# A change to a kernel

A Trainium2 kernel in Tile. Each change is traced through the code before it is run; then its result is given, and at the end why.

## The inputs

From the reference program:

~~~python
D_MODEL = 1024
BATCH = 1
SEQ = 2048
DEPTH = 2
DEC_BATCH = 8
DEC_SEQ = 8
PAST_LEN = 4096
PAGE_SIZE = 128
N_A = DEPTH // 2
N_B = DEPTH - N_A
D_RNN = D_MODEL
N_RNN_BLOCKS = 8
RNN_BLOCK = D_RNN // N_RNN_BLOCKS
CONV_W = 4
RGLRU_C = 8.0
N_HEADS = 16
HEAD_DIM = D_MODEL // N_HEADS
D_ATTN = N_HEADS * HEAD_DIM
Q_BLOCK = 128
EPS = 1e-6
kernel_name = "hawk_fox_yoco_step"
_drawn_inputs = setup_inputs
def setup_inputs(seed: int = 0) -> dict:
    key = jax.random.key(seed)
    ks = list(jax.random.split(key, 32))
    f32 = jnp.float32
    n_pages = PAST_LEN // PAGE_SIZE
    n_used = DEC_BATCH * n_pages
    n_pool = n_used + n_used // 4
    nrm = lambda k, s, sc: jax.random.normal(k, s, f32) * sc
    x_prompt = nrm(ks[0], (BATCH, SEQ, D_MODEL), 1.0)
    x_sample = nrm(ks[1], (DEC_BATCH, DEC_SEQ, D_MODEL), 1.0)
    b_f = jax.random.uniform(ks[2], (N_HEADS,), f32, 1.0, 6.0)
    cache_k = nrm(ks[3], (n_pool, PAGE_SIZE, N_HEADS, HEAD_DIM), 1.0)
    cache_v = nrm(ks[4], (n_pool, PAGE_SIZE, N_HEADS, HEAD_DIM), 1.0)
    cache_logf = jax.nn.log_sigmoid(nrm(ks[5], (n_pool, PAGE_SIZE, N_HEADS), 1.0) + b_f)
    state_rnn = nrm(ks[6], (N_A, DEC_BATCH, D_RNN), 0.5)
    state_conv = nrm(ks[7], (N_A, DEC_BATCH, CONV_W - 1, D_RNN), 1.0)
    page_table = jax.random.permutation(ks[8], n_pool)[:n_used].reshape(DEC_BATCH, n_pages).astype(jnp.int32)
    p_lam = jax.random.uniform(ks[9], (N_A, D_RNN), f32, 0.9, 0.999)
    return {
        "x_prompt": x_prompt,
        "x_sample": x_sample,
        "cache_k": cache_k,
        "cache_v": cache_v,
        "cache_logf": cache_logf,
        "state_rnn": state_rnn,
        "state_conv": state_conv,
        "page_table": page_table,
        "a_pre_norm": 1.0 + nrm(ks[10], (N_A, D_MODEL), 0.05),
        "a_post_norm": 1.0 + nrm(ks[11], (N_A, D_MODEL), 0.05),
        "a_w_in": nrm(ks[12], (N_A, D_MODEL, 2 * D_RNN), D_MODEL ** -0.5),
        "a_conv_w": nrm(ks[13], (N_A, CONV_W, D_RNN), CONV_W ** -0.5),
        "a_conv_b": nrm(ks[14], (N_A, D_RNN), 0.02),
        "a_w_ga": nrm(ks[15], (N_A, N_RNN_BLOCKS, RNN_BLOCK, RNN_BLOCK), RNN_BLOCK ** -0.5),
        "a_b_ga": nrm(ks[16], (N_A, D_RNN), 0.1),
        "a_w_gx": nrm(ks[17], (N_A, N_RNN_BLOCKS, RNN_BLOCK, RNN_BLOCK), RNN_BLOCK ** -0.5),
        "a_b_gx": nrm(ks[18], (N_A, D_RNN), 0.1),
        "a_lambda": jnp.log(p_lam) - jnp.log1p(-p_lam),
        "a_w_out": nrm(ks[19], (N_A, D_RNN, D_MODEL), D_RNN ** -0.5),
        "kv_norm": 1.0 + nrm(ks[20], (D_MODEL,), 0.05),
        "w_kv": nrm(ks[21], (D_MODEL, 2 * D_ATTN + N_HEADS), D_MODEL ** -0.5),
        "b_f": b_f,
        "b_pre_norm": 1.0 + nrm(ks[22], (N_B, D_MODEL), 0.05),
        "b_post_norm": 1.0 + nrm(ks[23], (N_B, D_MODEL), 0.05),
        "b_w_in": nrm(ks[24], (N_B, D_MODEL, 2 * D_ATTN), D_MODEL ** -0.5),
        "b_w_out": nrm(ks[25], (N_B, D_ATTN, D_MODEL), D_ATTN ** -0.5),
    }
def setup_inputs(seed=0):
    import zlib
    import numpy as np
    out = dict(_drawn_inputs(seed))
    spreads = {}
    factors = {}
    for name, (base, spread) in spreads.items():
        noise = np.random.default_rng([zlib.crc32(name.encode()), seed]).standard_normal(out[name].shape)
        drawn = base * np.exp(spread * noise) if base else spread * noise
        out[name] = __import__('jax').numpy.asarray(drawn.astype(out[name].dtype))
    for name, factor in factors.items():
        out[name] = (out[name] * factor).astype(out[name].dtype)
    return out
~~~

## The kernel

This version passes the check below. Parts that the changes do not touch are left out, as marked.

~~~python
from contextlib import ExitStack
from functools import partial
from itertools import islice
import concourse.bass as bass
import concourse.tile as tile
from concourse import mybir
from concourse.bass import ds
from concourse.masks import make_identity
from concourse._compat import with_exitstack
F32 = mybir.dt.float32
F32R = mybir.dt.float32r
I32 = mybir.dt.int32
# ... lines 13 to 17 left out
P = 128
D = 1024
KB = 8
SEQ = 2048
# ... lines 22 to 29 left out
WC = 256 + H
# ... lines 31 to 53 left out
class Turns:
    def __init__(self, nc, pattern):
        table = {"V": nc.vector, "G": nc.gpsimd, "A": nc.scalar}
        self.engines = [table[c] for c in pattern]
        self.i = 0
# ... lines 59 to 63 left out
ORDER = mybir.DependencyInfo(mybir.DependencyClass.NoSync, mybir.DependencyReason.DATA)
def f(ap):
    return ap.bitcast(F32)
@with_exitstack
def tile_hawk_fox(
    ctx: ExitStack,
    tc: tile.TileContext,
    x_prompt, x_sample, cache_k, cache_v, cache_logf, state_rnn, state_conv, page_table,
    a_pre_norm, a_post_norm, a_w_in, a_conv_w, a_conv_b, a_w_ga, a_b_ga, a_w_gx, a_b_gx,
    a_lambda, a_w_out, kv_norm, w_kv, b_f, b_pre_norm, b_post_norm, b_w_in, b_w_out,
    y_p, y_s, k_p, v_p, logf_p, rnn_p, conv_p, k_s, v_s, logf_s, rnn_s, conv_s,
):
    nc = tc.nc
    V, A, G, T, S = nc.vector, nc.scalar, nc.gpsimd, nc.tensor, nc.sync
    def cp(eng, out, in_):
        if eng is A:
            A.copy(out, in_)
        elif eng is G:
            G.tensor_scalar(out, in_, 1.0, 0.0, op0=ALU.mult, op1=ALU.add)
        else:
            V.tensor_copy(out, in_)
    def tt(eng, out, a, b, op):
        eng.tensor_tensor(out, a, b, op=op)
    place = {}
# ... lines 88 to 93 stand in the diff
        first = mms[0]().ins
        for d in after:
# ... lines 96 to 104 stand in the diff
    yp_flat = y_p.rearrange("o t d -> (o t) d")
    ks_flat = k_s.rearrange("b q h d -> (b q) (h d)")
    kp_flat = k_p.rearrange("o t h d -> (o t) (h d)")
    vs_flat = v_s.rearrange("b q h d -> (b q) (h d)")
    vp_flat = v_p.rearrange("o t h d -> (o t) (h d)")
    lfs_flat = logf_s.rearrange("b q h -> (b q) h")
    lfp_flat = logf_p.rearrange("o t h -> (o t) h")
    class SC:
        def __init__(self, i, t0, n, width):
            self.i, self.t0 = i, t0
            self.samp = NSAMP if i == 0 else 0
            self.cols = self.samp + n
            self.g0 = 0 if i == 0 else NSAMP + t0
            ng = -(-self.cols // width)
            nt = n // P
            edges = [0] + [self.samp + P * (nt * j // ng if i == 0 else -(-nt * j // ng)) for j in range(1, ng + 1)]
            self.groups = [(lo, hi - lo) for lo, hi in zip(edges, edges[1:])]
            self.mh = max(w for _, w in self.groups)
            self.tiles = [(0, NSAMP, True, 0)] if i == 0 else []
            self.tiles += [(self.samp + j, P, False, t0 + j) for j in range(0, n, P)]
    def super_chunks(sizes, width):
        assert sum(sizes) == SEQ
        return [SC(i, sum(sizes[:i]), n, width) for i, n in enumerate(sizes)]
    sca, scb = super_chunks(CHUNKS_A, 384), super_chunks(CHUNKS_B, 512)
# ... lines 129 to 131 left out
    for s in sca:
        s.oh, s.ol = ({c0: dt_(f"o{x}{s.i}_{c0}", [D, C]) for c0, C in s.groups} for x in "hl")
# ... lines 134 to 174 left out
    psum = {}
    def mmp(name="mm"):
        return psum["mm"].tile([P, 512], F32, name=name, tag="mm", bufs=4)
    def tpp(name="tp"):
        return psum["mm"].tile([P, 512], F32, name=name, tag="tp", bufs=2)
    small = ctx.enter_context(tc.tile_pool(name="small", bufs=4))
    def rsqrt(ss, m, scale, post=None, w=1):
# ... lines 182 to 184 left out
        for it in range(3):
# ... lines 186 to 191 left out
            if it == 2 and post is not None:
# ... lines 193 to 212 left out
    psum["mm"] = banks(lin, "mm0", 6)
    def prologue():
        with tc.tile_pool(name="pro", bufs=1, side="right") as pro:
# ... lines 216 to 227 left out
            for k in range(KB):
                T.transpose(tp[:, k * 43:(k + 1) * 43], rows[:, k * P:(k + 1) * P], ident[:43, :43])
# ... lines 230 to 244 left out
    def cache_sums(pro):
# ... lines 246 to 251 left out
        for b4 in range(2):
# ... lines 253 to 264 left out
            T.matmul(pre_ps[:, :H], lst[:, :], tot[:, :], start=True, stop=True)
# ... lines 266 to 281 left out
    class Later:
        def __init__(self):
            self.t, self.q = 0, []
        def after(self, d, fn):
            self.q.append((self.t + d, fn))
        def tick(self):
            self.t += 1
            due = [fn for t, fn in self.q if t <= self.t]
            self.q = [e for e in self.q if e[0] > self.t]
            for fn in due:
                fn()
        def flush(self):
            while self.q:
# ... lines 295 to 299 left out
    def mm3(ps, lh, ll, rh, rl, nk):
        for k in range(nk):
            T.matmul(ps, lh(k), rh(k), start=(k == 0), stop=False)
            T.matmul(ps, lh(k), rl(k), start=False, stop=False)
            T.matmul(ps, ll(k), rh(k), start=False, stop=(k == nk - 1))
    stage, wkeep = ExitStack(), ExitStack()
    wpool = {"st": sbuf(stage, "stage", "right"), "ns": 3}
    wkept = sbuf(wkeep, "slots")
    wslots = [(wkept, 0), (wkept, 1), (wkept, 2), (wpool["st"], 3)]
    def wtile(k):
        pool, i = wslots.pop(0)
        wslots.append((pool, i))
# ... lines 312 to 314 left out
    class Weights:
        def __init__(self, parts, g=None):
            self.parts, self.g = parts, g
            self.st, self.t = [], []
        def fetch(self):
# ... lines 320 to 325 left out
            self.st.append(st)
        def split(self):
            kh = len(self.t)
            wh, wl, st = (t[:, :, :self.w] for t in (*wtile(4), self.st[kh]))
            if self.g is None:
# ... lines 331 to 337 left out
            self.t.append((wh, wl))
        def ready(self):
            while len(self.t) < 2:
# ... lines 341 to 344 left out
        def h(self, lo, hi):
            return lambda k: self.t[k // 4][0][:, k % 4, lo:hi]
        def l(self, lo, hi):
            return lambda k: self.t[k // 4][1][:, k % 4, lo:hi]
    class Feed:
        def __init__(self, todo):
            self.todo = [Weights(*a) for a in todo]
        def fetch(self):
            free = wpool["ns"] - sum(len(w.st) - len(w.t) for w in self.todo)
            for w in self.todo:
                while free > 0 and len(w.st) < 2:
                    w.fetch()
                    free -= 1
        def split(self):
            w = self.todo[0] if self.todo else None
            if w and len(w.t) < len(w.st):
                w.split()
        def take(self):
            return self.todo.pop(0).ready()
    class Out:
        def __init__(self, src, slots):
            self.src, self.slots = src, slots
            self.raw, self.t = [], []
        def place(self, pool):
            self.pool = pool
            return self
        def fetch(self):
            j, q = divmod(len(self.raw), 4)
            if j < 2:
                raw = wpool["st"].tile([P, 4 * WC], F32, name="wst", tag="wst", bufs=wpool["ns"])[:, :1024].rearrange("p (k m) -> p k m", k=2)
                S.dma_start(raw[:, :, :], self.src[q * 256:(q + 1) * 256, j * 512:(j + 1) * 512].rearrange("(k p) m -> p k m", p=P))
                self.raw.append(raw)
        def split(self, n):
            while len(self.t) < n:
                i = len(self.t)
                if i < self.slots:
# ... lines 381 to 383 left out
                raw = self.raw[i]
                cp(A, wh, raw[:, :, :])
                tt(V, wl, raw[:, :, :], f(wh), ALU.subtract)
                self.t.append((wh, wl))
# ... lines 388 to 393 left out
    def alloc_groups(pool, s, lo, hi):
        return [alloc_x(pool, s.groups[g][1], g) for g in range(lo, hi)]
# ... lines 396 to 403 left out
    def turn(xt, m, xh, xl, col):
        for q in range(2):
            ps = tpp("tps")
            for k in range(4):
                T.transpose(ps[:, k * P:k * P + m], xt[:m, (q * 4 + k) * P:(q * 4 + k + 1) * P], ident[:m, :m])
            view = ps[:, :].rearrange("p (k t) -> p k t", k=4)[:, :, :m]
            evac_pair(xh[:, q * 4:q * 4 + 4, col:col + m], xl[:, q * 4:q * 4 + 4, col:col + m], view)
    class Norm0:
        def __init__(self, s, pool):
            self.s, self.pool = s, pool
            self.apreB = pool.tile([P, D], F32, name="apreB")
            self.xts, self.n = [], 0
            self.load(0)
            S.dma_start(self.apreB[:, :], a_pre_norm.broadcast_to([P, D]))
            for i in range(1, A0_BUFS):
                self.load(i)
        def load(self, i):
            if i < len(self.s.tiles):
# ... lines 422 to 424 left out
                self.xts.append(xt)
        def norm(self, n):
            todo = list(range(self.n, min(self.n + n, len(self.s.tiles))))
            self.n += len(todo)
            if not todo:
                return todo
            parts = small.tile([P, 2, 4], F32, name="sq8", tag="sq8")
            if self.s.tiles[todo[0]][2]:
                G.memset(parts[:, :, 0:1], 1.0)
            for k, i in enumerate(todo):
# ... lines 435 to 440 left out
            w = len(todo)
            tt(V, ss[:, :w], parts[:, 0, :w], parts[:, 1, :w], ALU.add)
            r = rsqrt(ss[:, :w], P, 1.0 / D, w=w)
            for k, i in enumerate(todo):
                m, xt = self.s.tiles[i][1], self.xts[i]
                V.scalar_tensor_tensor(xt[:m, :], xt[:m, :], r[:m, k:k + 1], self.apreB[:m, :], op0=ALU.mult, op1=ALU.mult)
            return todo
        def turned(self, xs, todo):
            while todo:
                for i in todo:
                    col, m, samp, tok = self.s.tiles[i]
                    g = max(g for g, (lo, _) in enumerate(self.s.groups) if lo <= col)
# ... lines 453 to 455 left out
                todo = self.norm(2)
                yield done
    def phase_a1(s, xs, a0, covered, feed, wk, out, then, begin):
        mh = s.mh
        sm = s.samp
        def front(n, c0, C, ups, us, up, W):
# ... lines 462 to 476 left out
            if s is sca[-1] and c0 == s.groups[-1][0]:
# ... lines 478 to 504 left out
        def scan(n, c0, C, a, w, ti, tg):
# ... lines 506 to 516 left out
            if s is sca[-1] and c0 == s.groups[-1][0]:
# ... lines 518 to 529 left out
        def decayed(tr, ti):
            n, c0, C, uc, uh, ul, tg, gh, gl = pend
            a, w = decay(n, c0, C, uc, tr, ti)
            ready.append((n, c0, C, a, w, ti, tg))
            if n == KB - 1:
                A.activation(w, w, AF.Sqrt, scale=0.25)
                scans.append(ready.pop())
            elif len(ready) == len(s.groups):
                w = ws.pop(n)
# ... lines 539 to 541 left out
        for n in range(KB):
# ... lines 543 to 550 left out
            for gi, (c0, C) in enumerate(s.groups):
                while covered < c0 + C:
# ... lines 553 to 579 left out
                if scans:
                    scan(*scans.pop(0))
# ... lines 582 to 594 left out
        scan(*scans.pop(0))
# ... lines 596 to 598 left out
        while scans:
            scan(*scans.pop(0))
    def states(s, pool):
        for st, cnt, done in ((st_s, 32, s.i == 0), (st_p, 4, s is sca[-1])):
            if not done:
                continue
            for j in range(2):
# ... lines 606 to 608 left out
                for k in range(4):
                    T.transpose(ps[:cnt, k * P:(k + 1) * P], st[:, j * 4 + k, :], ident[:, :])
# ... lines 611 to 617 left out
    def phase_a2(s, out, pool, put):
        lds, yps = {}, {}
        def load(i):
# ... lines 621 to 625 left out
            c0 = max(lo for lo, _ in s.groups if lo <= col)
            for lo, hi in ((0, 4), (4, KB)) if i < 2 else ((0, KB),):
                for t, d in ((oh, s.oh[c0]), (ol, s.ol[c0])):
                    S.dma_start(f(t[:, lo:hi, :m]), d[lo * P:hi * P, col - c0:col - c0 + m].rearrange("(k p) t -> p k t", p=P))
# ... lines 630 to 671 left out
        later.after(5, lambda: states(s, pool))
        for n, (i, j) in enumerate(jobs):
# ... lines 674 to 677 left out
            if j == 1:
                post(i)
                load(i + 2)
                later.after(3, lambda i=i: finish(i))
            yield 24 * 216
    def logf(s, pool):
# ... lines 684 to 698 left out
        for g0 in range(0, len(pts), 4):
            grp = pts[g0:g0 + 4]
            ps = tpp("lt")
            for j, (i, (col, m, samp, tok)) in enumerate(grp):
                T.transpose(ps[:H, j * P:(j + 1) * P], lf[:, i, :], ident[:, :])
# ... lines 704 to 720 left out
    def phase_b(s, x, feed, nk, early, order):
        def part(t, k, c0, n):
            return t[:, k, c0:c0 + n] if t.shape[1] == KB else t[:, c0 // P:(c0 + n) // P, k, :]
        xh, xl = (partial(part, t) for t in x)
        sm, nt = s.samp, len(s.tiles)
        with ExitStack() as es:
# ... lines 727 to 731 left out
            def keys(grp, cc, fb):
                w = len(grp) * P
                ps = tpp("kt")
                for j, (kf, tok) in enumerate(grp):
                    T.transpose(ps[:, j * P:(j + 1) * P], kf[:, fb * P:(fb + 1) * P], ident[:, :])
# ... lines 737 to 743 left out
            def token_major(kind, cc):
# ... lines 745 to 749 left out
                for i, (col, m, samp, tok) in enumerate(s.tiles):
# ... lines 751 to 765 left out
                    elif isk:
                        kfs.append((kf, tok))
                        if len(kfs) == 4 or i == nt - 1:
                            for fb in range(2):
                                later.after(2 + fb, lambda grp=kfs, cc=cc, fb=fb: keys(grp, cc, fb))
# ... lines 771 to 782 left out
            def feature_major(kind, cc):
                W = feed.take()
                for fb in range(2):
                    r = cc * 2 + fb
                    for c0, nn in s.groups:
# ... lines 788 to 807 left out
                        else:
# ... lines 809 to 811 left out
                            (A if s is scb[-1] and cc == 3 else S).dma_start(sg_d[r * P:(r + 1) * P, pt:pt + w], tg[:, so:nn])
# ... lines 813 to 825 left out
            for _ in forget:
                pass
    def sample_c(pool, lf):
# ... lines 829 to 836 left out
        T.matmul(ps[:H, :NSAMP], lf[:NSAMP, 0, :], lb[:, :], start=True, stop=True)
# ... lines 838 to 840 left out
    def drain(gen):
        for _ in gen:
# ... lines 843 to 846 left out
    class Side:
        def __init__(self, gen):
            self.gen, self.spent, self.live = gen, 0.0, True
        def upto(self, cost):
            while self.live and self.spent < cost:
# ... lines 852 to 863 left out
    known = set()
    def decode(es, turns, nraw, nktr, ahead):
# ... lines 866 to 868 left out
        G.affine_select(maskN[:, :], maskN[:, :], pattern=[[-1, DS]], compare_op=ALU.is_ge, fill=NEG, base=0,
                        channel_multiplier=1)
        qmask = pool.tile([P, DS], F32, name="qmask")
        V.tensor_reduce(qmask[:, :], ident[:, :].rearrange("p (a q) -> p q a", q=DS), axis=AX.X, op=ALU.add)
        rawn = pool.tile([P, 512], F32, name="rawn")
        G.memset(rawn[:, :], 0.0)
        pcs = [pool.tile([P, 64], F32, name=f"dpc{i}") for i in range(2)]
        for pc in pcs:
            G.memset(pc[:, :], 0.0)
        mx = pool.tile([P, P], F32, name="dmx")
        G.memset(mx[:, :], 0.0)
        mr = pool.tile([P, 16, DS], F32, name="dmr")
        G.memset(mr[:, :, :], 0.0)
        pn = pool.tile([32, 8, 32], F32, name="pn")
        G.memset(pn[:, :, :], 0.0)
        amask = pool.tile([P, 4], F32, name="amask")
        G.memset(amask[:, :], 0.0)
        for q in range(4):
            G.memset(amask[q * 32:(q + 1) * 32, q:q + 1], 1.0)
        sel = pool.tile([P, 64], F32, name="sel")
        tt(V, sel[:, :], ident[:, 0:64], ident[:, 64:128], ALU.add)
        qw = pool.tile([P, 4, 4, 32], F32, name="qw")
        last, qbs = [], {}
        def bank(name, tag="d"):
# ... lines 893 to 898 stand in the diff
            with ExitStack() as order:
                if len(last) >= 3:
                    order.enter_context(tc.issue_after(last[-3]))
# ... lines 902 to 907 stand in the diff
                page = cache[ds(regs[i], 1), :, hg * 8:(hg + 1) * 8, :]
                d = S.dma_start(raw[:, i, :], page.rearrange("o k h d -> (o k) (h d)"))
                came.append(d)
            last.append(d.ins)
            if ahead:
                place["S"] = d.ins
            return raw, came
        def new_rows(rows, b, hg):
            assert known >= {("k" if rows is ks_d else "v", hg * 2 + c) for c in range(2)}
            S.dma_start(rawn[:DS, :], rows[b * DS:(b + 1) * DS, hg * 512:(hg + 1) * 512])
            return rawn
        def fetch_q(b):
            qb = qbs[b] = pool.tile([P, 4, KB, DS], F32, name="qb", tag="qb")
            for a in range(4):
                S.dma_start(qb[a * 32:(a + 1) * 32], qs_d[b])
        def place_q(b, hg, pr):
            G.tensor_tensor(
                qw[:, pr].rearrange("p x (m q) -> p x m q", m=4),
                qbs[b][:, :, hg * 4 + pr, :].unsqueeze(2).to_broadcast([P, 4, 4, DS]),
                amask[:, :].unsqueeze(1).unsqueeze(3).to_broadcast([P, 4, 4, DS]), op=ALU.mult)
        class Turn:
            def __init__(self, it):
                self.b, self.hg = turns[it]
                self.next = turns[it + 1] if it + 1 < len(turns) else None
                self.dl, self.raws = Later(), []
# ... lines 933 to 935 left out
        def keys(t, xs):
            dl = t.dl
# ... lines 938 to 943 left out
                S.dma_start(t.cn[:, :, :], cn_d[hg * 8:(hg + 1) * 8, b * DS:(b + 1) * DS].unsqueeze(0).to_broadcast([DS, 8, DS]))
            def scores(g, pp, kt):
                sp = bank("dS", "d" if ahead or pp == 0 else "o")
                def score(h, x, a):
                    blk = (h * 2 + x) * 32
                    return T.matmul(sp[a * 32:(a + 1) * 32, h * P:(h + 1) * P], qw[:, pp * 2 + h // 2, h % 2 * 2 + x, :],
                                    kt[:, :, a, blk:blk + 32], start=(x == 0), stop=(x == 1))
                together([partial(score, h, x, a) for h in range(4) for x in range(2) for a in range(4)], beside=True)
                sv = t.sc[:, g * 4:(g + 1) * 4, pp * 4:(pp + 1) * 4, :].rearrange("p n h i -> p h n i")
                tt(V, sv, sp[:, :].rearrange("p (h n i) -> p h n i", h=4, n=4), sv, ALU.subtract)
                V.tensor_reduce(gmx[:, g, pp * 4:(pp + 1) * 4], sv, axis=AX.XY, op=ALU.max)
            def new_scores(raw):
                kx = (spare() if ahead else pool.tile([P, 512], F32, name="kx", tag="kx"))[:, :512]
                V.transpose(kx, raw[:, :])
                sp = bank("dS")
                def score(h, x):
                    blk = (h * 2 + x) * 32
                    return T.matmul(sp[:32, h * DS:(h + 1) * DS], qw[:, h // 2, h % 2 * 2 + x, :], kx[:, blk:blk + DS],
                                    start=(x == 0), stop=(x == 1))
                together([partial(score, h, x) for h in range(8) for x in range(2)])
                tt(V, t.cn[:, :, :], sp[:DS, :64].rearrange("p (h j) -> p h j", h=8), t.cn[:, :, :], ALU.subtract)
                tt(V, t.cn[:, :, :], t.cn[:, :, :], maskN[:, :].unsqueeze(1).to_broadcast([DS, 8, DS]), ALU.add)
                V.tensor_reduce(gmx[:DS, 2, :], t.cn[:, :, :], axis=AX.X, op=ALU.max)
# ... lines 967 to 981 stand in the diff
                    yield QK
        def softmax(t):
            dl = t.dl
            b, hg, gmx = t.b, t.hg, t.gmx
            if not ahead:
                t.raws = [pages(cache_v, b, hg, x) for x in range(2)]
# ... lines 988 to 993 stand in the diff
            m1 = pool.tile([8, DS], F32, name="dm1", tag="dm1")
            V.tensor_reduce(m1[:, :], mp[:8, :P].rearrange("h (a q) -> h q a", q=DS), axis=AX.X, op=ALU.max)
            V.tensor_scalar(mr[:8, :, :], m1[:, :].unsqueeze(1).to_broadcast([8, 16, DS]), -1.0, 0.0, op0=ALU.mult, op1=ALU.add)
            T.matmul(mp[:, P:P + 8], mr[:, :, :].rearrange("h a q -> h (a q)"), ident[:, :8], start=True, stop=True)
            nm = pool.tile([P, 8], F32, name="dnm", tag="dnm")
            V.tensor_copy(nm[:, :], mp[:, P:P + 8])
            if t.next and t.next[1] == 0:
                fetch_q(t.next[0])
            yield 3 * HOP
            ss = pool.tile([P, 2, 8], F32, name="dss", tag="dss")
            tt(V, t.cn[:, :, :], t.cn[:, :, :], nm[:DS, :].unsqueeze(2).to_broadcast([DS, 8, DS]), ALU.add)
            A.activation(pn[:DS, :, :DS], t.cn[:, :, :], AF.Exp)
            V.tensor_reduce(ss[:DS, 1, :], pn[:DS, :, :DS], axis=AX.X, op=ALU.add)
            for j in range(4):
                for h in (2 * j, 2 * j + 1):
                    A.activation(t.sc[:, :, h, :], t.sc[:, :, h, :], AF.Exp, bias=nm[:, h:h + 1], accum_out=ss[:, 0, h:h + 1])
                if t.next:
                    place_q(*t.next, j)
                yield HOP
            tt(V, ss[:DS, 0, :], ss[:DS, 0, :], ss[:DS, 1, :], ALU.add)
            dg = pool.tile([P, 8, DS], F32, name="ddg", tag="ddg")
            tt(V, dg[:, :, :], ss[:, 0, :].unsqueeze(2).to_broadcast([P, 8, DS]),
               qmask[:, :].unsqueeze(1).to_broadcast([P, 8, DS]), ALU.mult)
            sp = bank("dsum")
            T.matmul(sp[:, :64], ones[:, :], dg[:, :, :].rearrange("p h q -> p (h q)"), start=True, stop=True)
# ... lines 1019 to 1023 left out
            if ahead:
                for _ in range(4):
# ... lines 1026 to 1028 left out
            with paged() if ahead else ExitStack():
                for i in range(4):
                    S.dma_start(pd[:, :, i].rearrange("a l f -> l a f"), sy[i * 32:(i + 1) * 32].rearrange("p a x h q -> p a (x h q)"))
            S.dma_start(sx[:, :, :, :, :].rearrange("p i x h q -> p (i x h q)"), pd.rearrange("a l i f -> (a l) (i f)"))
            pt = pool.tile([32, 8, 32], F32, name="dpt", tag="dpt")
            V.transpose(pt[:, :, :].rearrange("p h x -> p (h x)"), pn[:, :, :].rearrange("p h x -> p (h x)"))
            pc = t.pc = pcs[(b * 2 + hg) % 2]
            A.copy(pc[:32, :].rearrange("p (h q) -> p h q", h=8), pt[:, :, :DS])
            t.sx = sx
        def values(t, xs):
            dl = t.dl
            b, hg, sx, pc = t.b, t.hg, t.sx, t.pc
            if xs[0] == 0:
                t.op = bank("dO", "o")
            op = t.op
            def products(i, raw, came):
                def mm(d, a):
                    c = ((i + d) % 2 * 2 + a) * 32
                    return T.matmul(op[c:c + 32, :256], sx[:, d, i // 4, a * 4:(a + 1) * 4, :].rearrange("p h q -> p (h q)"),
                                    raw[:, d, a * 256:(a + 1) * 256],
                                    start=(i + d < 2), stop=(i + d == NPG - 1))
                together([partial(mm, d, a) for d in range(4) for a in range(2)], came, True)
            def new_products(raw):
                for a in range(2):
                    T.matmul(op[a * 32:(a + 1) * 32, :256], pc[:, a * 32:(a + 1) * 32], raw[:, a * 256:(a + 1) * 256],
# ... lines 1054 to 1060 stand in the diff
                dl.tick()
# ... lines 1062 to 1069 stand in the diff
            sp = bank("dres")
            for pr in range(4):
                T.matmul(sp[:, pr * 16:(pr + 1) * 16], ob[:, pr % 2 * P:(pr % 2 + 1) * P], sel[:, pr * 16:(pr + 1) * 16],
                         start=True, stop=True)
            for h2 in range(2):
                hp = slice(h2 * 64, (h2 + 1) * 64)
                pv_ = sp[hp, :64].rearrange("p (r h q) -> p r h q", r=4, h=2)
                rv = t.rb[hp, :].rearrange("p (r h q) -> p r h q", r=4, h=2)
                tt(V, oTs[hp, hg * 4:(hg + 1) * 4, b * DS:(b + 1) * DS], pv_[:, :, h2, :], rv[:, :, h2, :], ALU.mult)
        def period(p, t, n):
            chain_ = softmax(t)
            if n:
                begin(n)
            for who, x in (("v", 5), ("k", 0), ("v", 6), ("k", 1), ("v", 7), ("k", 2), ("k", 3), ("v", 0), ("k", 4),
                           ("v", 1), ("k", 5), ("v", 2), ("k", 6), ("v", 3), ("k", 7), ("v", 4)):
                if (who, x) == ("v", 0):
                    yield from chain_
                if who == "k" and n:
                    yield from keys(n, [x])
                elif who == "v" and (t if x < 5 else p):
                    yield from values(t if x < 5 else p, [x])
                if x > 4 or who == "k" and x < 4:
                    yield from islice(chain_, 2)
        fetch_q(turns[0][0])
# ... lines 1094 to 1098 left out
        if ahead:
# ... lines 1100 to 1109 left out
    def attention(es):
# ... lines 1111 to 1124 left out
        kbs.append(pool.tile([P, SEQ], F32R, name="kbt1"))
# ... lines 1126 to 1157 left out
        loaded = set()
# ... lines 1159 to 1161 left out
        def load_keys(h):
            kb = kbs[h % 2]
            loaded.add(h)
            for lo, hi in halves(h):
                queue[0].dma_start(f(kb[0:64, lo:hi]), kd_d[h * HD:(h + 1) * HD, 1, lo:hi])
                queue[0].dma_start(f(kb[64:67, lo:hi]), nc_d[h, :, lo:hi])
        def load_head(h):
            hr = slice(h * HD, (h + 1) * HD)
            ka = pool.tile([P, SEQ], F32R, name="ka", tag="ka", bufs=2)
            for lo, hi in halves(h):
                queue[0].dma_start(f(ka[:, lo:hi]), kd_d[h * HD:(h + 1) * HD, :, lo:hi].rearrange("d x t -> (d x) t"))
# ... lines 1173 to 1183 left out
        def top(u, j, ck):
# ... lines 1185 to 1192 left out
            T.matmul(ps[:, :w], qb[0:96, j * P:(j + 1) * P], kb[0:96, ck * 512:ck * 512 + w], start=True, stop=True)
            if ck < qc:
                place["V"] = V.reduce_max(mx[:, j, ck:ck + 1], ps[:, :w], axis=AX.X).ins
# ... lines 1196 to 1198 left out
            if j == 3 and ck == qc:
                later.after(1, lambda: tops(u))
        def tops(u):
            h, qc = units[u]
            m = mrows[u % 2]
            V.tensor_reduce(m[:, :4], mxs.pop(u)[:, :, :qc + 1], axis=AX.X, op=ALU.max)
            def row():
                ps = ps3.tile([P, 512], F32, name="mps", tag="sx", bufs=3)
                T.transpose(ps[:, :P], m[:, :], ident[:, :])
                for j in range(4):
                    A.mul(qbs[u % NQ][96:100, j * P:(j + 1) * P], ps[:4, :P], less[:, j:j + 1])
            later.after(1, row)
        accs, a_l = [], Turns(nc, ADD)
        def finish(u, ops, acc):
# ... lines 1213 to 1222 left out
            accs.append((qc, acc))
            if len(accs) == 4 or h == H - 1:
                later.after(2, lambda todo=accs[:]: total(h2, sums, todo, h >= H - 2))
                accs.clear()
            if u >= len(units) - 4:
                later.after(5, lambda oT=[oTs_[qc]]: norm(pr, sums, qc, 1, oT))
            elif u % 8 == 7:
                later.after(5, lambda oT=[oTs_[c] for c in range(4)]: norm(pr, sums, 0, 4, oT))
        def total(h2, sums, todo, single):
            ps = ps3.tile([P, 512], F32, name="tot", tag="sx", bufs=3)
            for qc, acc in todo:
                T.matmul(ps[qc * 32:(qc + 1) * 32, :], ones[:, :32], acc[:, :], start=True, stop=True)
            cs = pool.tile([P, 512], F32, name="cs", tag="cs")
            rows = slice(0, P) if len(todo) == 4 else slice(qc * 32, (qc + 1) * 32)
            A.copy(cs[rows, :], ps[rows, :])
            if single:
                for qc, acc in todo:
# ... lines 1240 to 1243 left out
        def norm(pr, sums, q0, n, oT):
# ... lines 1245 to 1252 left out
            def gate(qc, sg):
                ps = ps3.tile([P, 512], F32, name="rp", tag="sx", bufs=3)
                T.matmul(ps[:, :], sel[:, qc, :], rr[:, :], start=True, stop=True)
# ... lines 1256 to 1260 left out
                if n == 4:
                    later.after(AFT, store)
                else:
                    store()
            def fetch(qc):
# ... lines 1266 to 1268 left out
                later.after(3, lambda: gate(qc, sg))
            for qc in range(q0, q0 + n):
                later.after((3 + 2 * (qc % 2) + (AFT + 7) * (qc // 2) if n == 4 else 2 * (qc - q0)), lambda qc=qc: fetch(qc))
        tasks = [(u, j, ck) for u, (h, qc) in enumerate(units) for j in range(4) for ck in range(qc + 1)]
        nks = [(qc + 1) * 4 for _, qc in units]
        start = [sum(nks[:u]) for u in range(len(units))]
        done = [0, 0, 0]
        def advance(tick):
# ... lines 1277 to 1281 left out
            while done[0] < min(need, len(tasks)):
                u, j, ck = tasks[done[0]]
                while done[1] <= min(u + 1, len(units) - 1):
# ... lines 1285 to 1293 left out
        load_low(1)
        queue[0] = S
        for _ in range(3):
            later.tick()
            yield 300
        ops = acc = None
        pair = []
        wide = [0]
        def scores_bank():
            if dec_done:
                wide[0] += 1
                if wide[0] % 2:
                    return psum["dec"].tile([P, 512], F32, name="st", tag="do"[wide[0] // 2 % 2], bufs=1)
            return ps3.tile([P, 512], F32, name="st", tag="st", bufs=2)
        lows = [2]
        def loads():
            while lows[0] < len(units):
                v = lows[0]
                if tick < (start[v - 2] if v < 4 else min(max(start[v - 2], start[v - 3] + AFT), start[v] - 3)):
                    break
                with paged():
                    load_low(v)
                lows[0] += 1
            h, k = divmod(tick, 40)
# ... lines 1318 to 1323 stand in the diff
                ka, kb = heads[h], kbs[h % 2]
                qa, qb = qas[u], qbs[u % NQ]
                lo = max(0, k - qc * 4) * P
                ks = slice(k * P, (k + 1) * P)
                ps = scores_bank()
                place["T"] = T.matmul(ps[:, lo:], ka[:, ks], qa[:, lo:], start=True, stop=False).ins
                T.matmul(ps[:, lo:], kb[:, ks], qb[:, lo:], start=False, stop=(k < qc * 4))
                if k >= qc * 4:
                    T.matmul(ps[:, lo:lo + P], identB[:, :], causal[:, :], start=False, stop=True)
                done[2] = u + (k == nks[u] - 1)
                if k == 0:
                    p = acc = pool.tile([P, 512], F32, name="acc", tag="acc", bufs=NACC)
                else:
                    p = pool.tile([P, 512], F32, name="p", tag="p", bufs=NP)
                pair.append((k, lo, p, A.activation(p[:, lo:], ps[:, lo:], AF.Exp)))
                def product(u=u, h=h, todo=pair, acc=acc, last=(k == nks[u] - 1)):
                    nonlocal ops
                    if todo[0][0] == 0:
                        ops = ops2[:, u % 2 * 256:u % 2 * 256 + 256]
                    def mm(k, lo, p, r):
                        a0 = (lo // P + 1 - r) // 2
# ... lines 1345 to 1352 stand in the diff
                    if last:
                        finish(u, ops, acc)
                if k % 4 == 3:
                    later.after(2, product)
                    pair = []
                before = done[0]
                advance(tick)
                tick += 1
                later.tick()
                if k + sum(nks[u - u % 4:u]) == 0 and h + 1 < H:
                    load_keys(h + 1)
                yield 4.1 * (512 - lo) * 0.42 + (done[0] - before) * 213
    lent, dec_done = {}, []
    rows = [(NSAMP, None, x1s_d[:, :], ys_flat)]
    rows += [(P, t, x1_d[t:t + P], yp_flat[t:t + P]) for t in range(SEQ - P, -1, -P)]
    proj = {}
    def project_ready(es):
        pool = sbuf(es, "projw", "right")
        proj["g"] = pool.tile([P, D], F32, name="bpostB")
        S.dma_start(proj["g"][:, :], b_post_norm.broadcast_to([P, D]))
        out = proj["out"] = Out(b_w_out[0], 0).place(pool)
        with ExitStack() as st:
            wpool["st"], wpool["ns"] = sbuf(st, "projs", "right"), 2
            out.fetch()
# ... lines 1377 to 1380 left out
    def project(es):
# ... lines 1382 to 1384 left out
        def gated_rows(i, og):
            m, t, res, _ = rows[i]
            if t is None:
# ... lines 1388 to 1390 left out
        def residual(i, x1):
            m, t, res, _ = rows[i]
# ... lines 1393 to 1417 left out
                     ps=lambda j: lent["psum"].tile([P, 512], F32, name="y", tag="st", bufs=2))]
        def part(i, fn, *names):
            if i < len(rows):
                fn(i, *(sets[i % 2][n] for n in names))
# ... lines 1422 to 1425 left out
        for i in range(len(rows)):
            b = sets[i % 2]
            yps = []
            for j in range(2):
                ps = b["ps"](j)
                out.product(ps, rows[i][0], j, b["oh"], b["ol"])
                yps.append(ps)
# ... lines 1433 to 1441 left out
    def b_in(order):
        todo = [([(0, src[:, c0 + c * 256:c0 + (c + 1) * 256])], g) for kind, c in order for src, c0, g in [b_cols[kind]]]
        todo[0][0].append((256, w_kv[:, 2 * D:]))
        return todo
# ... lines 1446 to 1458 left out
    def shared(parts, nk, early=False):
        with ExitStack() as es:
            i = parts[0][0].i
            wpool["st"], wpool["ns"] = sbuf(es, f"wb_{i}"), 1 if i == 0 else NS
            feed = Feed([w for *_, order in parts for w in b_in(order)])
# ... lines 1464 to 1467 left out
    def steps(gen, n):
        for _ in range(n):
            next(gen)
    es0, es1, xe0, te0, wo = (ExitStack() for _ in range(5))
    a00 = Norm0(sca[0], sbuf(es0, "a0_0", "right"))
    todo = a00.norm(2)
    out = Out(a_w_out[0], 4)
    x0, a2 = [], []
    def turn0():
        es0.close()
        a2.append(phase_a2(sca[0], out, sbuf(te0, "a2_0", "right"), lambda g: (*x0, g)))
        out.place(sbuf(wo, "wo_0", "right"))
    xs = []
    recur(sca[0], a00.turned(xs, todo), xs, 0, ExitStack(), out, turn0, lambda: next(a2[0]), prologue)
# ... lines 1482 to 1485 left out
    wslots[:] = [w for w in wslots if w[0] is wkept]
# ... lines 1487 to 1492 left out
    for make, name in ((lambda p: logf(scb[0], p), "z_0"), (cache_sums, "past")):
        with ExitStack() as es:
            for _ in make(sbuf(es, name, "right")):
# ... lines 1496 to 1506 left out
    todo = a01.norm(3)
# ... lines 1508 to 1510 left out
    a01 = a01.turned(xs, todo)
# ... lines 1512 to 1515 left out
    wslots.append((wst, 3))
# ... lines 1517 to 1520 left out
    def turn1():
        es1.close()
        a2.append(phase_a2(sca[1], out, sbuf(te1, "a2_1", "right"),
                           lambda g: (*(t[:, (g - lim) // P] for t in x1), 0) if g < end else (g - end,)))
        out.place(sbuf(wo, "wo_1", "right"))
# ... lines 1526 to 1529 left out
    wo.close()
    wslots[:] = [w for w in wslots if w[0] is wkept]
    def back():
        for j in range(4):
            for t, d in zip(x1, (xh_d, xl_d)):
                S.dma_start(f(t[:, j]), d[j])
        return x1
    gen = shared([(scb[1], lambda: x1, B_ENDS), (scb[2], back, B_ORDER)], 9)
    steps(gen, 6)
    te1.close()
    stage.close()
    dec, att, last = ExitStack(), ExitStack(), ExitStack()
    def beside():
        yield from decode(dec, turns[FIRST:], 4, 2, True)
        dec.close()
        dec_done.append(True)
        yield from project_ready(last)
    side = Side(beside())
    share = SHARE * (16 - FIRST) * TURN / (1024 / 128 * 24 * 4112 * 0.42 + 950000)
    side.along(gen, share)
    xe1.close()
    wkeep.close()
    lin.close()
    psum["att"] = banks(att, "psa", 6)
# ... lines 1554 to 1559 stand in the diff
    last.close()
_INS = ["x_prompt", "x_sample", "cache_k", "cache_v", "cache_logf", "state_rnn", "state_conv", "page_table",
        "a_pre_norm", "a_post_norm", "a_w_in", "a_conv_w", "a_conv_b", "a_w_ga", "a_b_ga", "a_w_gx", "a_b_gx",
        "a_lambda", "a_w_out", "kv_norm", "w_kv", "b_f", "b_pre_norm", "b_post_norm", "b_w_in", "b_w_out"]
_OUTS = [(1, 2048, 1024), (8, 8, 1024), (1, 2048, 16, 64), (1, 2048, 16, 64), (1, 2048, 16), (1, 1, 1024),
         (1, 1, 3, 1024), (8, 8, 16, 64), (8, 8, 16, 64), (8, 8, 16), (1, 8, 1024), (1, 8, 3, 1024)]
def build(inputs):
    import numpy as _np
    import concourse.bacc as _bacc
    import concourse.tile as _tile
    from concourse import mybir as _mybir
    nc = _bacc.Bacc("TRN2", target_bir_lowering=False, num_devices=1)
    arrays, args = {}, []
    for name in _INS:
        a = _np.ascontiguousarray(inputs[name])
        arrays[f"in_{name}_dram"] = a
        args.append(nc.dram_tensor(f"in_{name}_dram", a.shape, _mybir.dt.from_np(a.dtype), kind="ExternalInput").ap())
    for i, shape in enumerate(_OUTS):
        args.append(nc.dram_tensor(f"out_{i}_dram", shape, F32, kind="ExternalOutput").ap())
    with _tile.TileContext(nc, schedule_with_timeline_sim=True) as tc:
        tile_hawk_fox(tc, *args)
    return nc, arrays
def kernel(**inputs):
    from concourse.bass_utils import run_bass_kernel_spmd as _run
# ... lines 1584 to 1586 left out
~~~

## The check

Each version is built for the chip and then run in the instruction-level simulator with its race detector on. The run must end, and the outputs must be finite and agree with the reference within bounds. A version can fail by a data race, a semaphore race, a deadlock, NaN or inf, wrong values, a read of memory that it has not written, or a refusal by the build. The simulator fills memory that was never written with NaN and refuses most reads of bytes that still belong to an earlier tile. Tile gives a tile its slot at its first write; tiles of one tag take their slots in the order in which the code first writes them, while other ready work may be reordered; a deadlock over slots is found when the kernel is built.

## Change 1, to the kernel above

~~~diff
--- before.py
+++ after.py
@@ -88,6 +88,26 @@
     def behind(engine, ins):
         if engine in place:
             tc.add_manual_dep(ins, place[engine].name, ORDER)
+    class Runs:
+        def __init__(self):
+            self.q, self.open, self.slots = [], False, 0
+        def add(self, bank, slot, fn):
+            self.q.append((bank, slot, fn))
+            if not self.open:
+                self.force()
+        def force(self, n=0):
+            while len(self.q) > n:
+                self.q.pop(0)[2]()
+        def beside(self):
+            used = set()
+            while self.q and not (self.q[0][0] and self.q[0][0] in used):
+                used.add(self.q[0][0])
+                self.q.pop(0)[2]()
+        def slot(self, n):
+            self.slots += 1
+            while any(s is not None and s <= self.slots - n for _, s, _ in self.q):
+                self.q.pop(0)[2]()
+    runs = Runs()
     def paged():
         return tc.issue_after(place["S"]) if "S" in place else ExitStack()
     def together(mms, after=(), beside=False):
@@ -96,9 +116,11 @@
             tc.add_manual_dep(first, d.ins.name, SYNC)
         if beside:
             behind("T", first)
+        last = first
         with tc.high_priority(), tc.issue_after(first):
             for mm in mms[1:]:
-                mm()
+                last = mm().ins
+        return last
     xs_flat = x_sample.rearrange("b q d -> (b q) d")
     xp_flat = x_prompt.rearrange("o t d -> (o t) d")
     ys_flat = y_s.rearrange("b q d -> (b q) d")
@@ -893,6 +915,7 @@
             return psum["dec"].tile([P, 512], F32, name=name, tag=tag, bufs=1)
         def spare():
             if ahead:
+                runs.slot(nraw)
                 return pool.tile([P, 2048], F32, name="sy", tag="raw", bufs=nraw)
             return pool.tile([P, 4096], F32, name="sy", tag="ktr", bufs=nktr)[:, :2048]
         def pages(cache, b, hg, g):
@@ -902,6 +925,7 @@
                 regs = nc.values_load_multi_w_load_instructions(
                     pt1[0:1, b * NPG + g * 4:b * NPG + g * 4 + 4], engines=[SP], min_val=0, max_val=NPOOL - 1,
                     skip_runtime_bounds_check_because="the table was held between the first page and the last")[1]
+            runs.slot(nraw)
             raw = pool.tile([P, 4, 512], F32, name="raw", tag="raw", bufs=nraw)
             came = []
             for i in range(4):
@@ -967,15 +991,22 @@
             for x in xs:
                 g, n = divmod(x, 4)
                 if n == 0:
+                    runs.force(1)
                     t.kts = [pool.tile([P, 4, 4, 256], F32, name="ktr", tag="ktr", bufs=nktr) for _ in range(2)]
                 raw, _ = pages(cache_k, b, hg, x)
                 if x == (3 if ahead else 0):
                     fetch_c()
                     t.rown = new_rows(ks_d, b, hg)
                 for pp in range(2):
+                    if n == 0 and pp == 1:
+                        runs.force()
                     behind("V", V.transpose(t.kts[pp][:, n], raw[:, :, pp * 256:(pp + 1) * 256]).ins)
                     if n == 3:
-                        dl.after(1 + pp, lambda g=g, pp=pp, kt=t.kts[pp]: scores(g, pp, kt))
+                        run = partial(scores, g, pp, t.kts[pp])
+                        if runs.open:
+                            runs.add("d", None, run)
+                        else:
+                            dl.after(1 + pp, run)
                     if (g, n, pp) == (1, 0, 0):
                         new_scores(t.rown)
                     dl.tick()
@@ -988,6 +1019,7 @@
             while dl.q:
                 dl.tick()
                 yield HOP
+            runs.force()
             V.tensor_reduce(mx[:, :8], gmx[:, :, :].rearrange("p g h -> p h g"), axis=AX.X, op=ALU.max)
             mp = bank("dm")
             T.transpose(mp[:, :P], mx[:, :], ident[:, :])
@@ -1054,7 +1086,12 @@
                              start=False, stop=True)
             for x in xs:
                 raw, came = t.raws.pop(0) if t.raws else pages(cache_v, b, hg, x)
-                dl.after(2 if ahead and x == 0 else 1, lambda i=x * 4, raw=raw, came=came: products(i, raw, came))
+                slot = runs.slots
+                run = partial(products, x * 4, raw, came)
+                if runs.open and x:
+                    runs.add(None, slot, run)
+                else:
+                    dl.after(2 if ahead and x == 0 else 1, partial(runs.add, None, slot, run))
                 if x == 5:
                     t.rown = new_rows(vs_d, b, hg)
                 yield 2 * PV
@@ -1062,8 +1099,9 @@
                 yield 2 * PV
             if xs[-1] < 7:
                 return
-            dl.after(1, lambda: new_products(t.rown))
             dl.flush()
+            runs.force()
+            new_products(t.rown)
             ob = pool.tile([P, 256], F32, name="ob", tag="ob")
             A.copy(ob[:, :], op[:, :256])
             yield PV
@@ -1318,6 +1356,7 @@
             if k == 16 and h + 1 < H:
                 with paged():
                     load_head(h + 1)
+        runs.open = True
         for u, (h, qc) in enumerate(units):
             for k in range(nks[u]):
                 loads()
@@ -1345,8 +1384,9 @@
                         return T.matmul(ops[r * HD:(r + 1) * HD, a0 * P:], vvs[h % 2][:, k, :],
                                         p[:, :].rearrange("p (a r c) -> p a r c", a=2, r=2)[:, a0:, r, :],
                                         start=(k == 0), stop=(last and k == todo[-1][0] - 1 + r))
-                    together([partial(mm, k, lo, p, r) for k, lo, p, _ in todo for r in range(2) if lo <= (2 + r) * P],
-                             [todo[-1][3]])
+                    place["T"] = together([partial(mm, k, lo, p, r) for k, lo, p, _ in todo for r in range(2) if lo <= (2 + r) * P],
+                                          [todo[-1][3]])
+                    runs.beside()
                     for k, lo, p, _ in todo:
                         if k:
                             tt(a_l(), acc[:, lo:], acc[:, lo:], p[:, lo:], ALU.add)
@@ -1554,6 +1594,8 @@
     cost = sum(4.1 * 0.42 * (512 - max(0, k - qc * 4) * P) + 213 for qc in range(4) for k in range(4 * qc + 4)) * H
     side.along(attention(att), ((16 - FIRST) * TURN - side.spent) / (cost * SPAN))
     place.clear()
+    runs.open = False
+    runs.force()
     side.upto(1e12)
     project(last)
     att.close()
~~~

### Trace

1. The diff, hunk by hunk.
   - `Runs` is a queue of `(bank, slot, fn)` with `add`, `force`, `beside` and `slot`. `open` starts False.
   - `together` now returns its last instruction. No memory changes.
   - `spare()` (when `ahead`) and `pages()` call `runs.slot(nraw)` before taking a tile of tag `raw`, with nraw = 4 in `beside()`.
   - `keys` calls `runs.force(1)` before the two new `ktr` tiles and `runs.force()` before the second one's first write. When open, `scores` is queued under bank "d".
   - `softmax` calls `runs.force()` before reading `gmx`.
   - `values` sends `products` to the queue directly when open and x is not 0, and otherwise through `dl.after`. It writes PSUM tile `dO`, tag "o".
   - The tail of `values` does flush, force, then `new_products`.
   - `attention` sets `open = True`, sets `place["T"]` from the product group and calls `runs.beside()`.
   - After the attention, `open = False` and the queue is forced.

2. Tag `raw`, 4 slots. Could a new raw tile be first written before a queued reader of its slot is traced? Each `pages` or ahead `spare` raises `slots`. A product made at slots = s holds tile s. Taking tile s+4 calls `slot(4)`, which pops while some queued s <= s+4-4. The reader is therefore traced before the slot is reused. The x = 0 product sits in `dl` rather than the queue, but only until the tick in v1, two tiles later (k4, v1), which is inside four slots. This closes.

3. Tag `ktr`, 2 slots. At x = 4, `force(1)` leaves at most the newest entry. The queue is in order, so the pp = 0 scores of x = 3 are out. The pp = 1 scores may stay, but `runs.force()` at `n == 0 and pp == 1` traces them before the second tile's first write. When a product is the newest entry, both scores are already out. This closes.

4. `qw`. Could a delayed `scores` read the next turn's queries? `place_q(*t.next, j)` is in `softmax(t)`, after the added `runs.force()`, so every score of t is traced first. Scores of turn n are queued at k3. All four `place_q` calls of `softmax(t)` have run by then, so they get no less of n's `qw` than before. The two k = 7 scores are also out before `gmx` is reduced.

5. Bank "d", bufs=1. `beside` cannot trace a `dS` between pieces of softmax: the added `runs.force()` has traced t's scores, and n's are queued only from k3 on, after softmax. `dm` is written and copied out with no yield between its printed lines. Lines 1019 to 1023 after `dsum` are left out. A later reader there would still be a reader of its own tile, which the next `dS` must wait for, and nothing printed makes that reader depend on the `dS`. `beside` stops at a second "d" in one call. No cycle shows.

6. Order of the products into `op`. The deciding lines are
   `if runs.open and x: runs.add(None, slot, run)`
   `else: dl.after(2 if ahead and x == 0 else 1, partial(runs.add, None, slot, run))`.
   The accumulation flag is `start=(i + d < 2)` with i = x*4. Only x = 0 has a start: d = 0 on c = 0 and 32, d = 1 on c = 64 and 96. Is x = 0 always traced first?

7. Before the change, take t.dl's time as T at v0. x = 0 is queued for T+2. The single `dl.tick()` of v0 makes T+1. At v1, x = 1 is queued for T+1+1 = T+2. The tick of v1 makes T+2 and both are due. The list runs in insertion order, so x = 0 comes first and then x = 1.

8. After the change, with `open` True:
   - v0: `dl.after(2, add run0)`, due T+2. The tick makes T+1 and run0 stays in `dl`.
   - k4 in `period` uses `keys(n, [4])`, where `dl = n.dl`. Each Turn has its own `Later()`, so T+1 stands for t.
   - `chain_` was exhausted by `yield from chain_` before v0, so softmax cannot tick t.dl between v0 and v1.
   - v1: x = 1 is true, so `runs.add` puts run1 in the queue at once. Then `yield 2 * PV` gives the attention a chance to call `beside`, which pops run1 (bank None never blocks).
   - The tick of v1 makes T+2, and only now is run0 added, behind run1 or after run1 has already been traced.
   On every interleaving with v1 in the open state, run1 is traced before run0.

9. Could something restore the order? `force`, `beside` and `slot` all pop index 0, so none reverses entries. Both groups write the same bytes of `op`, so Tile keeps their traced write order; `together` only ties the later matmuls of a group behind its first. The PE completes matmuls in program order, as the Trainium skill's TensorE page states. Nothing restores it.

10. Effect on the bank. run1 (i = 4, d = 0..3) writes all four quadrants, 256 columns, with `start=False`. By the Trainium skill's PSUM page it adds where the bit is set and overwrites where it is clear. run0 then issues `start=True` on each quadrant, which clears the bits of that bank × quadrant and overwrites columns 0..255. Whatever run1 put there is gone. d = 2 and 3 of run0 accumulate onto run0's own values, and x = 2..7 and the new rows add on top. The result lacks x = 1, which is 4 pages or 512 of the 4096 past tokens, while the normaliser `ss` still counts their weights.

11. Does this path run? `beside()` runs `decode(..., 4, 2, True)` for `turns[FIRST:]`. The steering rate of `side.along(attention(att), ...)` spreads the turns left over the attention, whose first main step sets `runs.open = True`. Turns with v1 inside it are expected. The exact number depends on constants left out.

12. What kind of failure is it? The stale data under run1 is finite output of the earlier `dO` tile in tag "o", and run0 overwrites it, so no NaN survives. The accesses are all PE writes in queue order, so no race arises. run1's accumulate touches bytes last written by the previous `dO`, and a simulator that counts this as a read of an earlier tile would refuse it. The final numbers are wrong in either case.

13. Remaining places. `new_products` comes after `dl.flush()` and `runs.force()`, so it is last with `stop=True`. The x = 7 product is already queued. `place["T"]` now names the last product matmul, an earlier instruction on the same engine, and nothing printed makes a cycle through it. The final force empties the queue before `side.upto`.

14. Weighing. The slot, `ktr` and `qw` deferrals hold. The x = 0 / x = 1 inversion is certain for every decode turn whose v1 falls inside the attention, and it drops an eighth of the past from `y_s`. The forecast is finite but wrong sample outputs, with a refused stale accumulate as the lesser possibility.

Verdict before the run: it gives wrong values (chance of passing: 8 in 100).

### Result

The version read memory that it had not written, or went out of bounds.

~~~text
RuntimeError: Attempt to read data for psum tensor dO_20698 (id: 738) accessed memory that's potentially conflicting with
  - dO_19387 (line 915, id: 607)
~~~

## Trying a fix

Step 8 found this fault and step 12 allowed for the refusal. `dO_20698` is the turn's `op`, read by the accumulate of x = 1; `dO_19387`, from line 915, is the earlier tile of that bank. The repair must queue x = 1 after x = 0.

~~~diff
--- before.py
+++ after.py
@@ -1089,5 +1089,5 @@
                 slot = runs.slots
                 run = partial(products, x * 4, raw, came)
-                if runs.open and x:
+                if runs.open and x > 1:
                     runs.add(None, slot, run)
                 else:
~~~

With x = 1 also in `dl`, both are due at the tick of v1 and are added in list order, so the start matmuls come first. From x = 2 that tick has passed, so direct adds follow. Counting the `spare` of k4, x = 0 enters the queue three tiles after its own, inside the four slots. A fault in the left-out lines or a wait formed by the new `place["T"]` could still show, but nothing printed makes one. Chance of passing: 82 in 100.

The patched version passed the check.

The pass confirms that adding x = 1 after x = 0 removes the refused read; the patched version was not run on a chip. The patch cures the order. It gives up nothing that the change could keep: x = 1 now waits in `dl` until v1's tick, but x = 0 is added only at that tick, and x = 1 must not go before it. Testing also that `dl.q` is empty, in place of `x > 1` but beside the test that x is not 0, should give the same order; that form was not run.

## Why change 1 failed

In this group the matmul with `start=True` has to be the first to write its quadrant of the bank. The Trainium skill's PSUM page gives the rule: a matmul without start adds where the bit is set, so where an earlier tile left the bits set, it reads what that tile left. Before the change one list, `t.dl`, kept the order by insertion. A chip would be harmed too: the later starts discard x = 1, whose weights `ss` still counts.

The trace in hindsight. Steps 6 to 10 reached the cause. The wrong turn is in steps 12 and 14: step 12 saw that a simulator might count the accumulate as a read of an earlier tile and refuse it, and step 14 ranked that as the lesser possibility.

The check's text states that the simulator refuses most reads of bytes that still belong to an earlier tile, and a `start=False` first access of `dO` is such a read wherever it may accumulate. `bank("dO", "o")` with `bufs=1` shows that the slot had an earlier owner. The refusal comes at that matmul, before any output can be compared, so "wrong in either case" does not describe how the run ends.

Step 2 also miscounts. Between v0's own page and v1's tick the `raw` takes are three: k4's page, the `spare()` that `new_scores` makes at `(g, n, pp) == (1, 0, 0)`, and v1's page. Three is still inside the four slots, so its closing holds.

To carry over. When a change gives the pieces of one accumulation group different routes to issue, check that the piece with `start=True` still comes first in each quadrant of the bank; if a `start=False` matmul is the first access of a new tile in a reused PSUM slot whose bits may still be set, expect the simulator to refuse the read before wrong values are compared.
